# A change to a kernel

A Trainium2 kernel in raw Bass. Each change is traced through the code before it is run; then its result is given, and at the end why.

## The inputs

From the reference program:

~~~python
D_MODEL = 1024
BATCH = 1
SEQ = 256
DEPTH = 2
GRID_W = 64
CTX_LEN = 256
HEAD_DIM = 64
BLOCK = 128
WINDOW = 128
ROPE_BASE = 10000.0
NORM_EPS = 1e-6
NEG_INF = -1e30
N_BRANCH = 4
BRANCH_WIDTH = 256
RW_HEADS = 4
RW_WIDTH = RW_HEADS * HEAD_DIM
RW_DECAY_LORA = 64
RW_AAA_LORA = 64
RW_MV_LORA = 32
RW_GATE_LORA = 128
RW_GN_EPS = 64e-5
SW_HEADS = 4
SW_KV_HEADS = 2
MLA_HEADS = 4
MLA_NOPE = 64
MLA_ROPE = 32
MLA_V = 64
MLA_Q_RANK = 256
MLA_KV_RANK = 128
GA_HEADS = 4
GA_KV_HEADS = 2
D_FF = 3584
N_EXPERTS = 8
TOP_K = 2
D_FF_EXPERT = 3584
MOE_BLOCK = 128
IN_WIDTHS = (4 * RW_WIDTH,
             SW_HEADS * HEAD_DIM, SW_KV_HEADS * HEAD_DIM, SW_KV_HEADS * HEAD_DIM,
             MLA_Q_RANK, MLA_KV_RANK, MLA_ROPE,
             GA_HEADS * HEAD_DIM, GA_KV_HEADS * HEAD_DIM, GA_KV_HEADS * HEAD_DIM,
             N_BRANCH * D_MODEL)
kernel_name = 'hybrid_flow_backbone'
~~~

The reference program's inputs, by name, type and shape:

~~~text
x: float32 [1, 256, 1024]
c: float32 [1, 1024]
ctx: float32 [1, 256, 1024]
c_ctx: float32 [1024]
w_mod: float32 [2, 1024, 6144]
b_mod: float32 [2, 6144]
norm1: float32 [2, 1024]
norm2: float32 [2, 1024]
w_in: float32 [2, 1024, 6560]
w_branch: float32 [2, 4, 256, 1024]
w_out: float32 [2, 1024, 1024]
rw_mu: float32 [2, 2, 1024]
rw_w0: float32 [2, 2, 256]
rw_w1: float32 [2, 2, 256, 64]
rw_w2: float32 [2, 2, 64, 256]
rw_a0: float32 [2, 2, 256]
rw_a1: float32 [2, 2, 256, 64]
rw_a2: float32 [2, 2, 64, 256]
rw_v0: float32 [1, 256]
rw_v1: float32 [1, 256, 32]
rw_v2: float32 [1, 32, 256]
rw_g1: float32 [2, 256, 128]
rw_g2: float32 [2, 128, 256]
rw_k_k: float32 [2, 256]
rw_k_a: float32 [2, 256]
rw_r_k: float32 [2, 256]
rw_ln_w: float32 [2, 256]
rw_ln_b: float32 [2, 256]
sw_sink: float32 [2, 4]
mla_q_norm: float32 [2, 256]
mla_w_uq: float32 [2, 256, 384]
mla_kv_norm: float32 [2, 128]
mla_w_ukv: float32 [2, 128, 512]
ga_q_norm: float32 [2, 64]
ga_k_norm: float32 [2, 64]
ffn_w1: float32 [1, 1024, 3584]
ffn_w3: float32 [1, 1024, 3584]
ffn_w2: float32 [1, 3584, 1024]
moe_router: float32 [1, 1024, 8]
moe_w1: float32 [1, 8, 1024, 3584]
moe_w3: float32 [1, 8, 1024, 3584]
moe_w2: float32 [1, 8, 3584, 1024]
final_norm: float32 [1024]
~~~

## The kernel

This version passes the check below. Parts that the changes do not touch are left out, as marked.

~~~python
import numpy as np
import concourse.bass as bass
from concourse import mybir
from contextlib import ExitStack
P = 128
D = 1024
KD = D // P
CTX = 256
LAT = 256
TOK = CTX + LAT
DEPTH = 2
UW = 2048
UC = UW // KD
RING = 4
MOE_RING = 7
HALF = UW // 2
CH = 128
NCH = TOK // CH
HD = 64
EXPERTS = 8
FF = 3584
FT = FF // P
PAIRS = FF // UC
SLOTS = 128
# ... lines 25 to 30 stand in the diff
LARGEST = BIG_PASSES[0]
# ... lines 32 to 56 left out
_n = 0
# ... lines 58 to 64 stand in the diff
FIRST_CN = CN["heads"]
# ... lines 66 to 110 left out
QC, KC, VC, PTB = 20, 24, 28, 34
# ... lines 112 to 125 left out
        rows, cols = key
# ... lines 127 to 131 left out
    def tick(self, sem, *step):
        by = 1 + self.left_out.pop(sem.name, 0)
        self.count[sem.name] = self.count.get(sem.name, 0) + by
        self.marks[step] = (sem.name, self.count[sem.name])
        return sem, by
# ... lines 137 to 144 left out
def backbone(nc, wstream, small, vecs, consts, router, xin, out, known):
# ... lines 146 to 148 left out
    with ctx:
        def sb(name, shape, dt=F32):
            return ctx.enter_context(nc.sbuf_tensor(name, shape, dt))
        def sem(name):
            return ctx.enter_context(nc.semaphore(name))
# ... lines 154 to 173 left out
        half = sb("half", [P, 2, 2, NCH])
# ... lines 175 to 186 left out
        bank = [ctx.enter_context(nc.psum_tensor(f"bank{i}", [P, TOK], F32)) for i in range(8)]
        unit_loaded = [sem(f"unit_loaded{i}") for i in range(RING)]
        moe_loaded = [sem(f"moe_loaded{i}") for i in range(MOE_RING)]
# ... lines 190 to 194 left out
        products = sem("products")
# ... lines 196 to 198 left out
        tick = book.tick
        by_name = {s.name: s for s in (unit_used, products, vectors, scalars, pooled)}
        def done(*step):
            name, value = book.known.get(step, ("products", 1))
            return by_name[name], value
# ... lines 204 to 207 left out
        def C(name, n=128, at=0):
            return cn[:, CN[name] + at:CN[name] + at + n]
        def S(name, at=0, n=128):
            return sm[:, SM[name] + at:SM[name] + at + n]
        def rows(h):
            return slice(HD * (h % 2), HD * (h % 2) + HD)
# ... lines 214 to 284 left out
        ftm = T(0, 4).rearrange("p a b -> p (a b)").rearrange("p (t d) -> p t d", t=2)
        acc = T(4, 4).rearrange("p a b -> p (a b)").rearrange("p (k t) -> p k t", k=KD)
        def part(name, shape, at):
            return nc.alloc_sbuf_tensor_at(name, shape, F32R, offset=at)
# ... lines 289 to 292 left out
        more = T(25, 12).rearrange("p a b -> p (a b)").rearrange("p (s w) -> p s w", s=MOE_RING - RING)
# ... lines 294 to 299 left out
                   "gates": (split_tiles("h_high_gates", 8), h_low),
# ... lines 301 to 313 left out
        def moe_slot(q):
            s = q % MOE_RING
            r = (DENSE_UNITS + s) % RING
            return (ring[:, r, :], ring_low[:, r, :]) if s < RING else (more[:, s - RING, :], more_low[:, s - RING, :])
# ... lines 318 to 324 left out
        xh = part("tokens_high", [P, KD, SLOTS], tile_at(8))
        xl = part("tokens_low", [P, KD, SLOTS], tile_at(10))
        gh = part("hidden_high", [P, FT, SLOTS], tile_at(14))
        xs = nc.alloc_sbuf_tensor_at("tokens", [P, KD, SMALL], F32, offset=tile_at(8))
        gs = nc.alloc_sbuf_tensor_at("hidden", [P, FT, SMALL], F32, offset=tile_at(14))
        gl = part("hidden_low", [P, FT, SLOTS], hT_at)
        def order_room(name, shape, at, dt=F32):
# ... lines 332 to 335 left out
        count8, place8, room8, more8, until8, since8, left8 = (
# ... lines 337 to 344 left out
        ys = part("y_rows_high", [P, D], tile_at(21))
        yl = part("y_rows_low", [P, D], tile_at(41))
        slot_gate = rs[:, 0:1]
# ... lines 348 to 360 stand in the diff
        by_name.update({s.name: s for s in (more_products, more_scalars, more_vectors)})
        e_products, e_scalars, e_vectors = sem("e_products"), sem("e_scalars"), sem("e_vectors")
        moe_used = sem("moe_used")
        half_out, half_added = sem("half_out"), sem("half_added")
# ... lines 365 to 367 left out
        def in_pass(i, *step):
            name, value = book.known.get(step, ("e_products", 1))
            s = by_name[name]
# ... lines 371 to 376 stand in the diff
            return PAIRS * (i - (sum(b < i for b in BIG_PASSES) if isinstance(i, int) else len(BIG_PASSES)))
# ... lines 378 to 457 left out
        def _(pe):
            def mm(o, lhsT, rhs, first=True, last=True):
                return nc.tensor.matmul(o, lhsT, rhs, start=first, stop=last)
# ... lines 461 to 1214 left out
            mm(bank[6][:, 16:24], C("ones"), picked[:, 0, :], True, False)
# ... lines 1216 to 1248 stand in the diff
                kind = "wide" if wide else "small"
                slots_next = SLOTS if wide_next else SMALL
                to = slice(0, SLOTS if wide else SMALL)
                full = isinstance(i, int) and i == LARGEST
                def here(*step):
                    return in_pass(i, kind, *step)
                def before(*step):
                    return in_pass(i - 1, *step)
# ... lines 1257 to 1289 stand in the diff
                    ins.then_inc(*tick(e_products, kind, "hidden turned", p))
                def scatter_last(g):
                    if g < 2:
                        pe.wait_ge(*before("y kept", g))
                        pe.wait_ge(*before("gathered low" if wide else "gathered kept", g))
# ... lines 1295 to 1323 stand in the diff
                        if not wide and b == 0 and p >= 2:
# ... lines 1325 to 1332 stand in the diff
                    if p == 3:
                        for g in range(2, 4):
                            scatter_last(g)
                    if p == 5:
                        pe.wait_ge(*here("gates picked"))
# ... lines 1338 to 1341 left out
                            ins = nc.tensor.transpose(bank[0][:, t * P:(t + 1) * P], pm[:, 0, t, :], C("ident"))
                        ins.then_inc(*tick(e_products, kind, "gates turned"))
                        if full:
                            pe.wait_ge(*done("more gates picked"))
                            pe.wait_ge(*here("added", 3))
                            for t in range(2):
                                mm(bank[1][:, LAT:LAT + 2], pm2[:, 1, t, :], C("ones", 2), t == 0, t == 1)
                            for t in range(2):
                                ins = nc.tensor.transpose(bank[1][:, t * P:(t + 1) * P], pm2[:, 0, t, :], C("ident"))
# ... lines 1351 to 1373 stand in the diff
                                                   for n in range(2) for c in range(2)])
                    else:
                        by_unit(2 * PAIRS + q,
# ... lines 1377 to 1391 stand in the diff
                    pe.wait_ge(*done("square", ("final",), k))
# ... lines 1393 to 1395 left out
            pe.sem_inc(e_products, per_pass(e_products))
            pe.sem_inc(moe_used, MOE_UNITS)
            pe.wait_ge(*done("first picked"))
# ... lines 1399 to 1405 stand in the diff
                expert_pass(i)
# ... lines 1407 to 1423 left out
        def _(act):
            act.dma_start(cn[:, 0:FIRST_CN], consts[:, 0:FIRST_CN]).then_inc(const_loaded, 16)
            def f(o, i, func, **kw):
                return nc.scalar.activation(o, i, func, **kw)
# ... lines 1428 to 1843 left out
            def expert_pass(i, wide_next=False):
# ... lines 1845 to 1849 left out
                def here(*step):
                    return in_pass(i, kind, *step)
                def before(*step):
                    return in_pass(i - 1, *step)
                def keep(o, src, after, *name):
                    act.wait_ge(*here(*after))
                    f(o, src, ACT.Copy).then_inc(*tick(e_scalars, kind, *name))
# ... lines 1857 to 1871 left out
                def keep_hidden(p):
                    keep((gh if wide else gs)[:, 2 * p:2 * p + 2, :],
                         bank[5 - 3 * (p % 2)][:, 0:LAT].rearrange("p (k t) -> p k t", k=2)[:, :, to], ("hidden turned", p),
                         "hidden kept", p)
# ... lines 1876 to 1880 left out
                def second_half(p):
                    act.wait_ge(*here("spent", 2 * p + 1))
                    if p >= 2:
                        act.wait_ge(*here("hidden", p - 2))
                    f(halves_of[p % 2], bank[3 + p % 2][SMALL:SLOTS, :], ACT.Copy).then_inc(half_out, 1)
                def small_gate(p):
# ... lines 1887 to 1927 stand in the diff
                        keep(ptg[:, :], bank[0][:, 0:LAT], ("gates turned",), "gates kept")
                        if full:
                            act.wait_ge(*done("more gates turned"))
                            f(slot_gate2, bank[1][:, LAT:LAT + 1], ACT.Copy)
                            f(ptg2[:, :], bank[1][:, 0:LAT], ACT.Copy).then_inc(*tick(more_scalars, "more gates kept"))
# ... lines 1933 to 1952 stand in the diff
                        act.wait_ge(*here("spent", MOE_UNITS - 1))
                        for n in range(2):
# ... lines 1955 to 1963 stand in the diff
                pass_end(e_scalars, kind)
            for b in range(2):
                act.wait_ge(*done("first gathered", b))
# ... lines 1967 to 1983 left out
        def _(dve):
# ... lines 1985 to 1990 left out
            def chain(ins):
                fresh[0] += 1
                ins.then_inc(*tick(vectors, "chain", fresh[0]))
                own()
# ... lines 1995 to 2303 left out
                step(vx.tensor_tensor(FG_of[n % 2][:, 0], DD[:, 1], mask("eye64"), ALU.add), "F1", l, n)
# ... lines 2305 to 2350 left out
                step(vx.tensor_tensor(FG_of[n % 2][:, 1], DD[:, 0], mask("eye64"), ALU.add), "G1", l, n)
# ... lines 2352 to 2544 left out
            for l in range(DEPTH):
# ... lines 2546 to 2563 left out
                if l == 0:
                    at = LAYER_START[l]
                    weights_low(at + FFN_AT + 4)
                    def hidden_low(k):
                        dve.wait_ge(*done("hidden high", l, k))
                        step(vx.tensor_tensor(hid_low[:, k, :], T(k), hid_high[:, k % 4, :].bitcast(F32), ALU.subtract),
                             "hidden low", l, k)
# ... lines 2571 to 2575 left out
                        step(vx.tensor_tensor(T(t), T(28 + t % 2), bank[4 + t % 4][:], ALU.mult), "hidden", l, t)
# ... lines 2577 to 2587 left out
                            add_square(("n1", 1), t - 1, slice(0, TOK))
# ... lines 2589 to 2602 stand in the diff
            def slot_parts(wide):
                return [(slice(0, SLOTS), C("iota", SLOTS))] if wide else \
# ... lines 2605 to 2633 left out
            def order_experts():
                vx.memset(over_f[:], 0.0)
                chain(vx.scalar_tensor_tensor(left8[:], count8[:], 8.0, C("lane8", 8), ALU.mult, ALU.subtract))
                chain(vx.tensor_scalar(left8[:, 0:1], left8[:, 0:1], 16.0 * TOK, None, ALU.add))
                chain(vx.tensor_tensor(over8[:], by_rows_of(left8[:], 8), by_columns_of(left8[:], 8), ALU.is_gt))
                chain(vx.reduce_sum(place8[:], over8[:], AX.X))
# ... lines 2640 to 2646 stand in the diff
                for n in (2, 3):
                    chain(vx.scalar_tensor_tensor(more8[:], left8[:], n * SMALL + 0.5, more8[:], ALU.is_gt, ALU.add))
# ... lines 2649 to 2656 left out
                chain(vx.tensor_tensor(chosen[:, 0:n, :], by_rows_of(place8[:], n), by_columns_of(C("place", n), n),
                                       ALU.is_equal))
            def choose_again():
                n, m = EXPERTS - 1, AGAIN + 1
                chain(vx.tensor_tensor(chosen[:, n:n + m, :], by_rows_of(until8[:], m), by_columns_of(C("iota", m), m),
                                       ALU.is_gt))
                chain(vx.tensor_tensor(chosen_of[:, n:n + m, :], by_rows_of(since8[:], m), by_columns_of(C("iota", m), m),
                                       ALU.is_le))
# ... lines 2665 to 2674 left out
                chain(vx.scalar_tensor_tensor(shift_of[:], C("iota", m), float(SMALL), shift_of[:], ALU.mult, ALU.add))
# ... lines 2676 to 2702 left out
            def expert_pass(i, wide_next=False):
                wide = not is_small(i)
                first = isinstance(i, int) and i == 0
                full = isinstance(i, int) and i == LARGEST
                kind = "wide" if wide else "small"
                slots_next = SLOTS if wide_next else SMALL
                book.again(e_vectors)
                def here(*step):
                    return in_pass(i, kind, *step)
                def before(*step):
                    return in_pass(i - 1, *step)
                def low(q):
                    if not wide or not AHEAD <= q < MOE_UNITS:
# ... lines 2716 to 2721 stand in the diff
                    add_rows(g).then_inc(*tick(e_vectors, kind, "added", g))
                def hidden_low(p):
                    if not wide:
                        book.leave_out(e_vectors)
                        return
                    dve.wait_ge(*here("hidden kept", p))
                    vx.tensor_tensor(gl[:, 2 * p:2 * p + 2, :], bank[5 - 3 * (p % 2)][:, 0:LAT].rearrange("p (k t) -> p k t", k=2),
                                     gh[:, 2 * p:2 * p + 2, :].bitcast(F32), ALU.subtract)\
                        .then_inc(*tick(e_vectors, kind, "hidden low", p))
                def hidden(p):
# ... lines 2732 to 2736 left out
                def add_half(p):
                    dve.wait_ge(half_out, small_turn(i) + (p + 1))
                    vx.tensor_tensor(halves_of[p % 2], halves_of[p % 2], bank[3 + p % 2][0:SMALL, :], ALU.add)\
                        .then_inc(half_added, 1)
                def small_hidden(p):
                    dve.wait_ge(*here("silu", p))
                    if p >= 2:
# ... lines 2744 to 2793 stand in the diff
                    if p == 2:
                        pick_gates(i).then_inc(*tick(e_vectors, kind, "gates picked"))
                        if full:
                            pick_more_gates().then_inc(*tick(more_vectors, "more gates picked"))
# ... lines 2798 to 2801 left out
                    if p == 9:
                        dve.wait_ge(*here("gates turned"))
                        pick_tokens(i + 1, wide_next).then_inc(*tick(e_vectors, kind, "tokens picked"))
                        if isinstance(i, int) and i + 1 == LARGEST:
                            pick_more().then_inc(*tick(more_vectors, "more tokens picked"))
                for b in range(2):
                    if not wide_next:
                        book.leave_out(e_vectors)
# ... lines 2810 to 2836 stand in the diff
                    half_of = slice(n * 512, (n + 1) * 512)
                    vx.scalar_tensor_tensor(yl[:, half_of], bank[6 + n][:], slot_gate,
# ... lines 2839 to 2850 stand in the diff
            for i in range(BIG_PASSES[-1] + 1):
# ... lines 2852 to 2877 left out
    def put(tiles):
        nonlocal n
        k, _, w = tiles.shape
        for b in range(2):
            stream[n].reshape(P, 2, KD, P)[:, b, :k, :max(0, min(P, w - b * P))] = tiles[:, :, b * P:b * P + P].transpose(1, 0, 2)
        n += 1
# ... lines 2884 to 2905 left out
        gates = w_in[l].reshape(KD, P, -1)[:, :, 2464:]
# ... lines 2907 to 2936 left out
        wide = e[i, :2 * PAIRS].reshape(PAIRS, 2, P, KD // 2, 2, UC)
# ... lines 2938 to 2976 left out
    tokens = np.concatenate([ctx[0], x[0]], 0)
# ... lines 2978 to 2981 left out
def constants():
    cn = np.zeros((P, NCN), np.float32)
    def put(name, m):
        cn[:m.shape[0], CN[name]:CN[name] + m.shape[1]] = m
# ... lines 2986 to 2997 left out
    put("eye64", np.tile(np.eye(HD), (2, 1)))
# ... lines 2999 to 3011 left out
    put("cos64", np.tile(np.cos(a), (4, 1)))
    put("sin64", np.tile(np.sin(a), (4, 1)))
    put("rot64", np.kron(np.eye(2), turn(HD)))
    a = angles(32)
    put("cos96", np.concatenate([np.ones((HD, LAT)), np.tile(np.cos(a), (2, 1))]))
    put("sin96", np.concatenate([np.zeros((HD, LAT)), np.tile(np.sin(a), (2, 1))]))
# ... lines 3018 to 3023 left out
# ... lines 3024 to 3029 stand in the diff
    put("sel", ((row % 32 == place % 2) & (row // 32 % 2 == place // 2)) * 1.0)
# ... lines 3031 to 3037 left out
    for _ in range(2):
# ... lines 3039 to 3046 left out
~~~

## The check

Each version is built for the chip and then run in the instruction-level simulator with its race detector on. The run must end, and the outputs must be finite and agree with the reference within bounds. A version can fail by a data race, a semaphore race, a deadlock, NaN or inf, wrong values, a read of memory that it has not written, or a refusal by the build. The simulator fills memory that was never written with NaN and refuses most reads of bytes that still belong to an earlier tile.

## Change 1, to the kernel above

~~~diff
--- before.py
+++ after.py
@@ -25,6 +25,7 @@
 MOE_UNITS = 3 * PAIRS
 AHEAD = 3
 SMALL = SLOTS // 2
+MORE = SLOTS // 4
 BIG_PASSES = (1, 3)
 BIG_PLACES = (1, 2)
 PLACE_OF_PASS = (1, 3, 2, 4, 5, 6, 7)
@@ -58,7 +59,7 @@
 for _name, _w in (("ones", 128), ("sel", 4), ("ident", 128), ("heads", 128), ("rot64", 128), ("rot96", 128), ("tri", 128),
                   ("cos64", 256), ("sin64", 256), ("cos96", 256), ("sin96", 256), ("band", 512),
                   ("strict0", 128), ("strict1", 128), ("incl0", 128), ("incl1", 128),
-                  ("near0", 64), ("near1", 64), ("far0", 64), ("far1", 64), ("eye64", 64), ("iota", 256), ("lane8", 8), ("sel8", 8), ("place", 7)):
+                  ("near0", 64), ("near1", 64), ("far0", 64), ("far1", 64), ("eye64", 64), ("iota", 256), ("lane8", 8), ("sel8", 8), ("place", 7), ("fold", MORE)):
     CN[_name] = _n
     _n += _w
 NCN = _n
@@ -348,13 +349,13 @@
         pm = T(23).rearrange("p (g t s) -> p g t s", g=2, t=2)
         ptg = part("slot_rows", [P, LAT], tile_at(24))
         past_layers, past_tables = vfirst_at, (cn_at + 4 * CN["sin64"] + 31) // 32 * 32
-        gh2 = part("more_hidden", [P, FT, SLOTS], past_layers)
-        ptg2 = part("more_slot_rows", [P, LAT], past_layers + 4 * FT * SLOTS)
-        ghid2 = nc.alloc_sbuf_tensor_at("more_ghid", [P, UC], F32, offset=past_layers + 4 * (FT * SLOTS + LAT))
-        x2 = part("more_tokens", [P, KD, SLOTS], past_tables)
-        ys2 = part("more_rows_high", [P, D], past_tables)
-        halves2 = nc.alloc_sbuf_tensor_at("more_halves", [P, 2, UW // KD * 2], F32, offset=past_tables + 4 * D)
-        yl2 = part("more_rows_low", [P, D], past_tables + 4 * D)
+        gh2 = nc.alloc_sbuf_tensor_at("more_hidden", [P, FT, MORE], F32, offset=past_layers)
+        gact2 = nc.alloc_sbuf_tensor_at("more_gact", [P, 2, 2, MORE], F32, offset=past_layers + 4 * FT * MORE)
+        ptg2 = part("more_slot_rows", [P, LAT], past_layers + 4 * (FT + 4) * MORE)
+        ys2 = part("more_rows_high", [P, D // 2], past_layers + 4 * ((FT + 4) * MORE + LAT))
+        yl2 = part("more_rows_low", [P, D // 2], past_layers + 4 * ((FT + 4) * MORE + LAT + D // 2))
+        x2 = nc.alloc_sbuf_tensor_at("more_tokens", [P, KD, MORE], F32, offset=past_tables)
+        halves2 = nc.alloc_sbuf_tensor_at("more_halves", [P, 2, 2 * UC], F32, offset=past_tables + 4 * KD * MORE)
         slot_gate2 = rs[:, 1:2]
         pm2 = T(ROWS).rearrange("p (g t s) -> p g t s", g=2, t=2)
         more_products, more_scalars, more_vectors = sem("more_products"), sem("more_scalars"), sem("more_vectors")
@@ -371,6 +372,8 @@
             return s, (i + 1) * per_pass(s) + value
         BOUNDARY = [(name, b) for name in ("y kept", "gathered kept", "gathered low") for b in range(2)] + \
             [(name, q) for name in ("next high", "next low") for q in range(AHEAD - (name == "next low"))]
+        def more_bank(p):
+            return bank[6 + p % 2 if p else 4]
         def is_small(i):
             return not isinstance(i, int) or i not in BIG_PASSES
         def small_turn(i):
@@ -1216,33 +1219,52 @@
             mm(bank[6][:, 16:24], C("ones"), picked[:, 1, :], False, True).then_inc(*tick(products, "ranks"))
             turn_tokens(0)
             turn_tokens(1)
-            def gather_tokens(b, slots):
+            def gather_tokens(b, slots, apart):
                 for k in range(4):
                     for t in range(2):
-                        ins = mm(bank[b][:, k * slots:(k + 1) * slots], ftm[:, t, (4 * b + k) * P:(4 * b + k + 1) * P],
+                        ins = mm(bank[b * (3 if apart else 1)][:, k * slots:(k + 1) * slots], ftm[:, t, (4 * b + k) * P:(4 * b + k + 1) * P],
                                  pm[:, 0, t, 0:slots], t == 0, t == 1)
                 return ins
             def gather_more():
                 for k in range(KD):
                     for t in range(2):
-                        ins = mm(bank[3][:, k * SMALL:(k + 1) * SMALL], ftm[:, t, k * P:(k + 1) * P], pm2[:, 0, t, 0:SMALL],
+                        ins = mm(bank[1][:, k * MORE:(k + 1) * MORE], ftm[:, t, k * P:(k + 1) * P], pm2[:, 0, t, 0:MORE],
                                  t == 0, t == 1)
                 ins.then_inc(*tick(more_products, "more gathered"))
+            def quarter(g):
+                return slice(g * MORE, (g + 1) * MORE)
+            def more_gate_up(q):
+                p, b = q // 2, q % 2
+                if b == 0 and p >= 3:
+                    pe.wait_ge(*done("more half out", p - 2))
+                for k in range(4):
+                    ins = mm(more_bank(p)[quarter(k), :], x2[:, 4 * b + k, :], moe_slot(q)[0][:, k * TOK:(k + 1) * TOK],
+                             b == 0, b == 1)
+                ins.then_inc(*tick(more_products, "more spent", q))
+            def more_down(q):
+                pe.wait_ge(*done("more hidden", q))
+                for n in range(2):
+                    for c in range(2):
+                        ins = mm(bank[1][quarter(2 * n + c), :], gh2[:, 2 * q + c, :],
+                                 moe_slot(2 * PAIRS + q)[0][:, c * D + n * 512:c * D + n * 512 + 512], q == 0, q == PAIRS - 1)
+                ins.then_inc(*tick(more_products, "more spent", 2 * PAIRS + q))
             def turn_more(p):
-                pe.wait_ge(*done("more hidden", p))
+                pe.wait_ge(*done("more half out", p))
                 if p >= 2:
-                    pe.wait_ge(*done("more hidden low", p - 2))
-                for c in range(2):
-                    ins = nc.tensor.transpose(bank[5 - 3 * (p % 2)][:, LAT + c * P:LAT + (c + 1) * P],
-                                              ghid2[:, c * P:(c + 1) * P], C("ident"))
+                    pe.wait_ge(*in_pass(LARGEST, "wide", "hidden low", p - 2))
+                for j in range(4):
+                    ins = mm(bank[5 - 3 * (p % 2)][:, LAT + j * MORE:LAT + (j + 1) * MORE],
+                             halves2[:, p % 2, j * P:(j + 1) * P], C("fold", MORE))
                 ins.then_inc(*tick(more_products, "more turned", p))
             def scatter_rows(g, more=False):
-                parts = [(ys, ptg), (yl, ptg)] + ([(ys2, ptg2), (yl2, ptg2)] if more else [])
                 for c in range(2):
-                    cols = slice((2 * g + c) * P, (2 * g + c + 1) * P)
-                    for n, (y, rows_at) in enumerate(parts):
-                        ins = mm(bank[g % 2][:, c * LAT:(c + 1) * LAT], y[:, cols], rows_at[:, :], n == 0,
-                                 n == len(parts) - 1)
+                    at = (2 * g + c) * P
+                    half_of, at2 = rows(at // 512), at % 512
+                    parts = [(ys[:, at:at + P], ptg[:, :]), (yl[:, at:at + P], ptg[:, :])]
+                    if more:
+                        parts += [(y[half_of, at2:at2 + P], ptg2[half_of, :]) for y in (ys2, yl2)]
+                    for n, (left, right) in enumerate(parts):
+                        ins = mm(bank[g % 2][:, c * LAT:(c + 1) * LAT], left, right, n == 0, n == len(parts) - 1)
                 return ins
             def expert_pass(i, wide_next=False):
                 wide = not is_small(i)
@@ -1257,33 +1279,45 @@
                 def hidden_ready(p):
                     return here("hidden low" if wide else "hidden kept", p)
                 def small_unit(q, factors):
-                    pe.wait_ge(moe_loaded[q % MOE_RING], i * (16 * MOE_UNITS // MOE_RING) + 16 * (q // MOE_RING + 1))
+                    loaded(q)
                     for o, left, cols, first, last in factors:
                         ins = mm(o, left, moe_slot(q)[0][:, cols], first, last)
                     ins.then_inc(*tick(moe_used, kind, "spent", q))
-                def by_unit(q, factors, low_done, more=(), more_room=()):
+                def by_unit(q, factors, low_done, beside=None):
                     low = moe_slot(q)[1]
                     high = moe_high(q)
                     pe.wait_ge(*(here("high", q) if q >= AHEAD else before("next high", q)))
                     for o, left, cols, first, _ in factors:
                         mm(o, left[0], high[:, cols], first, False)
                         mm(o, left[1], high[:, cols], False, False)
-                    for room_free in more_room:
-                        pe.wait_ge(*room_free)
-                    for o, left, cols, first, _ in more:
-                        mm(o, left, high[:, cols], first, False)
+                    if beside is not None:
+                        beside()
                     pe.wait_ge(*low_done)
                     for o, left, cols, _, last in factors:
                         ins = mm(o, left[0], low[:, cols], False, last)
-                    for o, left, cols, _, last in more:
-                        ins = mm(o, left, low[:, cols], False, last)
                     return ins.then_inc(*tick(moe_used, kind, "spent", q))
+                def loaded(q):
+                    pe.wait_ge(moe_loaded[q % MOE_RING], i * (16 * MOE_UNITS // MOE_RING) + 16 * (q // MOE_RING + 1))
+                def more_ahead(q):
+                    if q < 2 * PAIRS - 2:
+                        loaded(q + 2)
+                        if q + 2 in (2, 4):
+                            pe.wait_ge(*before("y kept", (q + 2) // 2 % 2))
+                        more_gate_up(q + 2)
+                    elif q < MOE_UNITS - 2:
+                        if q == 2 * PAIRS - 2:
+                            pe.wait_ge(*done("more gates kept"))
+                            pe.wait_ge(*here("added", 3))
+                        loaded(q + 2)
+                        more_down(q + 2 - 2 * PAIRS)
                 book.again(moe_used)
                 book.again(e_products)
                 def turn_hidden(p):
                     pe.wait_ge(*here("hidden", p))
                     if p >= 2:
                         pe.wait_ge(*hidden_ready(p - 2))
+                    if full:
+                        pe.wait_ge(*done("more hidden", p))
                     for c in range(2):
                         o, h = bank[5 - 3 * (p % 2)][:, c * P:c * P + to.stop], ghid[to, p % 2, c * P:(c + 1) * P]
                         ins = nc.tensor.transpose(o, h, C("ident")) if wide else mm(o, h, C("ident", SMALL)[to, :])
@@ -1295,29 +1329,28 @@
                     else:
                         pe.wait_ge(*here("added", g - 2))
                     if isinstance(i, int) and i == LARGEST + 1:
-                        pe.wait_ge(*done("more y kept", 1))
+                        pe.wait_ge(*done("more y kept"))
                     scatter_rows(g, isinstance(i, int) and i == LARGEST + 1).then_inc(*tick(e_products, kind, "scattered", g))
                 for p in range(PAIRS):
                     for b in range(2):
                         q = 2 * p + b
                         if q == 0:
                             pe.wait_ge(*before("gathered low" if wide else "gathered kept", 1))
-                            if full:
-                                pe.wait_ge(*done("more tokens low"))
                         if b == 0 and p >= 2:
                             if wide:
                                 pe.wait_ge(*here("hidden", p - 2))
                             else:
                                 pe.wait_ge(half_added, small_turn(i) + (p - 1))
+                        if full and q == 2:
+                            pe.wait_ge(*done("more half out", 0))
                         if wide:
                             by_unit(q, [(bank[3 + p % 2][:], (xh[:, 4 * b + k, :], xl[:, 4 * b + k, :]),
                                          slice(k * TOK, (k + 1) * TOK), b == 0 and k == 0, b == 1 and k == 3)
                                         for k in range(4)],
                                     here("low", q) if q >= AHEAD - 1 else before("next low", q),
-                                    [(bank[6 + p % 2][:], x2[:, 4 * b + k, :], slice(k * TOK, (k + 1) * TOK),
-                                      b == 0 and k == 0, b == 1 and k == 3) for k in range(4)] if full else (),
-                                    () if not full or b else
-                                    [done("more half added", p - 2) if p >= 2 else before("y kept", p)])
+                                    (lambda: more_ahead(q)) if full else None)
+                            if full and b == 0:
+                                turn_more(p)
                         else:
                             small_unit(q, [(bank[3 + p % 2][rows(k), :], xs[:, 4 * b + k, :], slice(k * TOK, (k + 1) * TOK),
                                             b == 0 and k < 2, b == 1 and k >= 2) for k in range(4)])
@@ -1325,8 +1358,6 @@
                             turn_hidden(p - 2)
                     if wide and p or p == PAIRS - 1:
                         turn_hidden(p - 1)
-                    if full and p:
-                        turn_more(p - 1)
                     if p == 1:
                         for g in range(2):
                             scatter_last(g)
@@ -1351,23 +1382,24 @@
                             ins.then_inc(*tick(more_products, "more gates turned"))
                 pe.wait_ge(*here("tokens picked"))
                 for b in range(2):
-                    pe.wait_ge(*(here("added", 3) if b else here("gates kept")))
-                    if full and b:
-                        pe.wait_ge(*done("more gates kept"))
-                    gather_tokens(b, slots_next).then_inc(*tick(e_products, kind, "gathered", b))
+                    if b == 0:
+                        pe.wait_ge(*here("gates kept"))
+                    elif wide:
+                        pe.wait_ge(*here("hidden", PAIRS - 2))
+                    else:
+                        pe.wait_ge(half_added, small_turn(i) + (PAIRS - 1))
+                    gather_tokens(b, slots_next, True).then_inc(*tick(e_products, kind, "gathered", b))
                 if isinstance(i, int) and i + 1 == LARGEST:
                     pe.wait_ge(*done("more tokens picked"))
+                    pe.wait_ge(*here("added", 3))
                     gather_more()
                 for q in range(PAIRS):
                     if q == 0:
                         pe.wait_ge(*hidden_ready(PAIRS - 5))
                         if full:
-                            pe.wait_ge(*done("more hidden low", PAIRS - 5))
-                            pe.wait_ge(*done("more half added", PAIRS - 1))
+                            pe.wait_ge(*done("more half out", PAIRS - 1))
                     if q >= PAIRS - 4:
                         pe.wait_ge(*hidden_ready(q))
-                        if full:
-                            pe.wait_ge(*done("more hidden low", q))
                     if not wide:
                         small_unit(2 * PAIRS + q, [(bank[6 + n][rows(c), :], gs[:, 2 * q + c, :],
                                                     slice(c * D + n * 512, c * D + n * 512 + 512), q == 0, q == PAIRS - 1)
@@ -1377,15 +1409,15 @@
                                 [(bank[6 + n][:], (gh[:, 2 * q + c, :], gl[:, 2 * q + c, :]),
                                   slice(c * D + n * 512, c * D + n * 512 + 512), q == 0 and c == 0, q == PAIRS - 1 and c == 1)
                                  for c in range(2) for n in range(2)],
-                                here("low", 2 * PAIRS + q),
-                                [(bank[n][:], gh2[:, 2 * q + c, :],
-                                  slice(c * D + n * 512, c * D + n * 512 + 512), q == 0 and c == 0, q == PAIRS - 1 and c == 1)
-                                 for c in range(2) for n in range(2)] if full else (),
-                                [here("gathered low" if wide_next else "gathered kept", b) for b in range(2)] if full and q == 0 else ())
+                                here("low", 2 * PAIRS + q), (lambda: more_ahead(2 * PAIRS + q)) if full else None)
                     if q == LAST_TURN:
                         turn_hidden(PAIRS - 1)
-                        if full:
-                            turn_more(PAIRS - 1)
+                if isinstance(i, int) and i + 1 == LARGEST:
+                    pe.wait_ge(half_added, small_turn(i) + PAIRS)
+                    pe.wait_ge(*done("more tokens kept"))
+                    for q in range(2):
+                        pe.wait_ge(moe_loaded[q], (i + 1) * (16 * MOE_UNITS // MOE_RING) + 16)
+                        more_gate_up(q)
                 pass_end(e_products, kind)
             def final_sums(some):
                 for k in some:
@@ -1399,7 +1431,7 @@
             for b in range(2):
                 for t in range(2):
                     pe.wait_ge(*done("tokens kept", 2 * t + b))
-                gather_tokens(b, SMALL).then_inc(*tick(products, "first gathered", b))
+                gather_tokens(b, SMALL, False).then_inc(*tick(products, "first gathered", b))
             for i in range(BIG_PASSES[-1] + 1):
                 expert_pass(i, i + 1 in BIG_PASSES)
             with pe.Fori(BIG_PASSES[-1] + 1, EXPERTS) as i:
@@ -1887,41 +1919,36 @@
                     act.wait_ge(half_added, small_turn(i) + (p + 1))
                     f(gact[to, p % 2, :], halves_of[p % 2][:, 0:UC], ACT.Silu).then_inc(*tick(e_scalars, kind, "silu", p))
                 def more_half(p):
+                    act.wait_ge(*done("more spent", 2 * p + 1))
+                    if p >= 2:
+                        act.wait_ge(*done("more turned", p - 2))
+                    f(halves2[:, p % 2, :], more_bank(p)[:], ACT.Copy).then_inc(*tick(more_scalars, "more half out", p))
+                def more_gate(p):
+                    act.wait_ge(*done("more turned", p))
                     if p >= 2:
                         act.wait_ge(*done("more hidden", p - 2))
-                    f(halves2[0:SMALL, p % 2, :], bank[6 + p % 2][SMALL:SLOTS, :], ACT.Copy)\
-                        .then_inc(*tick(more_scalars, "more half out", p))
-                def more_gate(p):
-                    act.wait_ge(*done("more half added", p))
-                    f(halves2[0:SMALL, p % 2, 0:UC], halves2[0:SMALL, p % 2, 0:UC], ACT.Silu)\
-                        .then_inc(*tick(more_scalars, "more silu", p))
-                def keep_more(p):
-                    act.wait_ge(*done("more turned", p))
-                    f(gh2[:, 2 * p:2 * p + 2, 0:SMALL],
-                      bank[5 - 3 * (p % 2)][:, LAT:TOK].rearrange("p (k t) -> p k t", k=2)[:, :, 0:SMALL], ACT.Copy)\
-                        .then_inc(*tick(more_scalars, "more hidden kept", p))
+                    f(gact2[:, p % 2, :, :], bank[5 - 3 * (p % 2)][:, LAT:LAT + 2 * MORE].rearrange("p (c t) -> p c t", c=2),
+                      ACT.Silu).then_inc(*tick(more_scalars, "more silu", p))
                 f(es[:, 2:3], V("eps"), ACT.Silu)
                 for p in range(PAIRS):
+                    if full:
+                        more_half(p)
                     high(2 * p + AHEAD)
                     if wide:
+                        if full:
+                            more_gate(p)
                         gate(p)
-                        if full:
-                            more_half(p)
                     else:
                         if p >= 2:
                             keep_hidden(p - 2)
                         second_half(p)
+                    if wide and p:
+                        keep_hidden(p - 1)
                     high(2 * p + AHEAD + 1)
                     if not wide:
                         small_gate(p)
-                    if full:
-                        more_gate(p)
-                    if full and p:
-                        act.wait_ge(*done("more turned", p - 1))
-                    if wide and p or p == PAIRS - 1:
+                    if not wide and p == PAIRS - 1:
                         keep_hidden(p - 1)
-                    if full and p:
-                        keep_more(p - 1)
                     if p == 5:
                         act.wait_ge(*here("gates turned"))
                         f(slot_gate, bank[0][:, LAT:LAT + 1], ACT.Copy)
@@ -1933,20 +1960,16 @@
                 for b in range(2):
                     slots_next = SLOTS if wide_next else SMALL
                     act.wait_ge(*here("spent", 2 * PAIRS - 1))
-                    keep((xh if wide_next else xs)[:, 4 * b:4 * b + 4, :], bank[b][:, 0:4 * slots_next].rearrange("p (k t) -> p k t", k=4), ("gathered", b),
+                    keep((xh if wide_next else xs)[:, 4 * b:4 * b + 4, :], bank[3 * b][:, 0:4 * slots_next].rearrange("p (k t) -> p k t", k=4), ("gathered", b),
                          "gathered kept", b)
                 if isinstance(i, int) and i + 1 == LARGEST:
                     act.wait_ge(*done("more gathered"))
-                    f(x2[:, :, 0:SMALL], bank[3][:].rearrange("p (k t) -> p k t", k=KD), ACT.Copy)\
+                    f(x2[:, :, :], bank[1][:, 0:KD * MORE].rearrange("p (k t) -> p k t", k=KD), ACT.Copy)\
                         .then_inc(*tick(more_scalars, "more tokens kept"))
                 for q in range(2 * PAIRS + AHEAD, MOE_UNITS):
                     high(q)
                     if q == 2 * PAIRS + AHEAD + LAST_TURN:
-                        if full:
-                            act.wait_ge(*done("more turned", PAIRS - 1))
                         keep_hidden(PAIRS - 1)
-                        if full:
-                            keep_more(PAIRS - 1)
                 for q in range(AHEAD):
                     if q == AHEAD - 1:
                         act.wait_ge(*here("gates kept"))
@@ -1955,9 +1978,7 @@
                             f(ys[:, n * 512:(n + 1) * 512], bank[6 + n][:], ACT.Copy, scale=slot_gate)\
                                 .then_inc(*tick(e_scalars, kind, "y high", n))
                         if full:
-                            for n in range(2):
-                                f(ys2[:, n * 512:(n + 1) * 512], bank[n][:], ACT.Copy, scale=slot_gate2)\
-                                    .then_inc(*tick(more_scalars, "more y high", n))
+                            f(ys2[:, :], bank[1][:], ACT.Copy, scale=slot_gate2).then_inc(*tick(more_scalars, "more y high"))
                     next_high(q)
                 act.wait_ge(*(here("next high", AHEAD - 1) if wide_next else here("y high", 1)))
                 f(es[:, 3:4], V("eps"), ACT.Copy).then_inc(*tick(e_scalars, kind, "pass left"))
@@ -2589,14 +2610,14 @@
                     weights_low(LAYER_START[1] + 1)
             def pick_more():
                 for t in range(2):
-                    for at in (0, SMALL):
-                        ins = vx.tensor_scalar(pm2[:, 0, t, at:at + SMALL], C("iota", SMALL, SLOTS),
+                    for at in range(0, SLOTS, MORE):
+                        ins = vx.tensor_scalar(pm2[:, 0, t, at:at + MORE], C("iota", MORE, SLOTS),
                                                pass_rank[:, t, LARGEST:LARGEST + 1], None, ALU.is_equal)
                 return ins
             def pick_more_gates():
                 for t in range(2):
-                    for at in (0, SMALL):
-                        ins = vx.tensor_scalar(pm2[:, 1, t, at:at + SMALL], C("iota", SMALL, SLOTS),
+                    for at in range(0, SLOTS, MORE):
+                        ins = vx.tensor_scalar(pm2[:, 1, t, at:at + MORE], C("iota", MORE, SLOTS),
                                                pass_rank[:, t, LARGEST:LARGEST + 1], pass_gate[:, t, LARGEST:LARGEST + 1],
                                                ALU.is_equal, ALU.mult)
                 return ins
@@ -2640,7 +2661,7 @@
             def rooms():
                 chain(vx.tensor_scalar(room8[:], place8[:], BIG_PLACES[0] - 0.5, float(SLOTS - SMALL), ALU.is_gt, ALU.mult))
                 chain(vx.scalar_tensor_tensor(room8[:], place8[:], BIG_PLACES[-1] + 0.5, room8[:], ALU.is_lt, ALU.mult))
-                chain(vx.tensor_scalar(more8[:], place8[:], float(BIG_PLACES[0]), float(SMALL), ALU.is_equal, ALU.mult))
+                chain(vx.tensor_scalar(more8[:], place8[:], float(BIG_PLACES[0]), float(MORE), ALU.is_equal, ALU.mult))
                 chain(vx.tensor_tensor(room8[:], room8[:], more8[:], ALU.add))
                 chain(vx.tensor_tensor(left8[:], count8[:], room8[:], ALU.subtract))
                 chain(vx.tensor_scalar(more8[:], left8[:], SMALL + 0.5, None, ALU.is_gt))
@@ -2716,6 +2737,8 @@
                         book.leave_out(e_vectors)
                         return
                     dve.wait_ge(*here("high", q))
+                    if full:
+                        dve.wait_ge(*done("more spent", q))
                     rest(q).then_inc(*tick(e_vectors, kind, "low", q))
                 def add_last(g):
                     dve.wait_ge(*here("scattered", g))
@@ -2744,50 +2767,35 @@
                         dve.wait_ge(*here("hidden turned", p - 2))
                     vx.tensor_tensor(ghid[0:SMALL, p % 2, :], gact[0:SMALL, p % 2, :], halves_of[p % 2][:, UC:2 * UC],
                                      ALU.mult).then_inc(*tick(e_vectors, kind, "hidden", p))
-                def add_more(p):
-                    dve.wait_ge(*done("more half out", p))
-                    vx.tensor_tensor(halves2[0:SMALL, p % 2, :], halves2[0:SMALL, p % 2, :], bank[6 + p % 2][0:SMALL, :],
-                                     ALU.add).then_inc(*tick(more_vectors, "more half added", p))
                 def more_hidden(p):
                     dve.wait_ge(*done("more silu", p))
-                    if p:
-                        dve.wait_ge(*done("more turned", p - 1))
-                    vx.tensor_tensor(ghid2[0:SMALL, :], halves2[0:SMALL, p % 2, 0:UC], halves2[0:SMALL, p % 2, UC:2 * UC],
+                    vx.tensor_tensor(gh2[:, 2 * p:2 * p + 2, :], gact2[:, p % 2, :, :],
+                                     bank[5 - 3 * (p % 2)][:, LAT + 2 * MORE:LAT + 4 * MORE].rearrange("p (c t) -> p c t", c=2),
                                      ALU.mult).then_inc(*tick(more_vectors, "more hidden", p))
-                def more_hidden_low(p):
-                    dve.wait_ge(*done("more hidden kept", p))
-                    vx.tensor_tensor(gh2[:, 2 * p:2 * p + 2, SMALL:SLOTS],
-                                     bank[5 - 3 * (p % 2)][:, LAT:TOK].rearrange("p (k t) -> p k t", k=2)[:, :, 0:SMALL],
-                                     gh2[:, 2 * p:2 * p + 2, 0:SMALL].bitcast(F32), ALU.subtract)\
-                        .then_inc(*tick(more_vectors, "more hidden low", p))
-                if full:
-                    vx.memset(ghid2[SMALL:SLOTS, :], 0.0)
                 if wide:
                     dve.wait_ge(*before("next high", AHEAD - 1))
+                    if full:
+                        dve.wait_ge(*done("more spent", AHEAD - 1))
                     rest(AHEAD - 1).then_inc(*tick(e_vectors, kind, "low", AHEAD - 1))
                 else:
                     book.leave_out(e_vectors)
                 for p in range(PAIRS):
                     low(2 * p + AHEAD)
                     if wide:
+                        if full:
+                            more_hidden(p)
                         hidden(p)
-                        if full:
-                            add_more(p)
                     else:
                         if p >= 2:
                             hidden_low(p - 2)
                         add_half(p)
+                    if wide and p:
+                        hidden_low(p - 1)
                     low(2 * p + AHEAD + 1)
                     if not wide:
                         small_hidden(p)
-                    if full and p:
-                        dve.wait_ge(*done("more hidden kept", p - 1))
-                    if wide and p or p == PAIRS - 1:
+                    if not wide and p == PAIRS - 1:
                         hidden_low(p - 1)
-                    if full:
-                        if p:
-                            more_hidden_low(p - 1)
-                        more_hidden(p)
                     if p in (1, 3):
                         add_last(p - 1)
                         add_last(p)
@@ -2810,27 +2818,20 @@
                         continue
                     dve.wait_ge(*here("gathered kept", b))
                     dve.wait_ge(*here("hidden", PAIRS - 1))
-                    vx.tensor_tensor(xl[:, 4 * b:4 * b + 4, :], bank[b][:].rearrange("p (k t) -> p k t", k=4),
+                    vx.tensor_tensor(xl[:, 4 * b:4 * b + 4, :], bank[3 * b][:].rearrange("p (k t) -> p k t", k=4),
                                      xh[:, 4 * b:4 * b + 4, :].bitcast(F32), ALU.subtract)\
                         .then_inc(*tick(e_vectors, kind, "gathered low", b))
-                if isinstance(i, int) and i + 1 == LARGEST:
-                    dve.wait_ge(*done("more tokens kept"))
-                    vx.tensor_tensor(x2[:, :, SMALL:SLOTS], bank[3][:].rearrange("p (k t) -> p k t", k=KD),
-                                     x2[:, :, 0:SMALL].bitcast(F32), ALU.subtract)\
-                        .then_inc(*tick(more_vectors, "more tokens low"))
                 for q in range(2 * PAIRS + AHEAD, MOE_UNITS):
                     low(q)
                     if q == 2 * PAIRS + AHEAD + LAST_TURN:
-                        if full:
-                            dve.wait_ge(*done("more hidden kept", PAIRS - 1))
                         hidden_low(PAIRS - 1)
-                        if full:
-                            more_hidden_low(PAIRS - 1)
                 for q in range(AHEAD - 1):
                     if not wide_next:
                         book.leave_out(e_vectors)
                         continue
                     dve.wait_ge(*here("next high", q))
+                    if isinstance(i, int) and i + 1 == LARGEST:
+                        dve.wait_ge(*done("more spent", q))
                     rest(q).then_inc(*tick(e_vectors, kind, "next low", q))
                 for n in range(2):
                     dve.wait_ge(*here("y high", n))
@@ -2839,12 +2840,9 @@
                                             ys[:, half_of].bitcast(F32), ALU.mult, ALU.subtract)\
                         .then_inc(*tick(e_vectors, kind, "y kept", n))
                 if full:
-                    for n in range(2):
-                        dve.wait_ge(*done("more y high", n))
-                        half_of = slice(n * 512, (n + 1) * 512)
-                        vx.scalar_tensor_tensor(yl2[:, half_of], bank[n][:], slot_gate2,
-                                                ys2[:, half_of].bitcast(F32), ALU.mult, ALU.subtract)\
-                            .then_inc(*tick(more_vectors, "more y kept", n))
+                    dve.wait_ge(*done("more y high"))
+                    vx.scalar_tensor_tensor(yl2[:, :], bank[1][:], slot_gate2, ys2[:, :].bitcast(F32), ALU.mult,
+                                            ALU.subtract).then_inc(*tick(more_vectors, "more y kept"))
                 dve.wait_ge(*here("y kept", 1))
                 vx.memset(mx[:, 3:4], 0.0)
                 pass_end(e_vectors, kind)
@@ -3024,6 +3022,7 @@
     put("band", np.concatenate([band[:P], band[P:]], 1))
     put("iota", np.tile(np.arange(256.0), (P, 1)))
     put("sel8", (row % 32 == np.arange(8)[None, :]) * 1.0)
+    put("fold", np.tile(np.eye(MORE), (P // MORE, 1)))
     put("place", np.tile(np.array(PLACE_OF_PASS, np.float64), (P, 1)))
     put("lane8", np.tile(np.arange(8.0), (P, 1)))
     place = np.arange(4)[None, :]
~~~

### Trace

1. The hunks, in order.
- `MORE = SLOTS // 4` = 32, and constant "fold" of 32 columns.
- Overlay buffers: `gh2`, `gact2`, `ptg2`, `ys2`, `yl2` after `past_layers`; `x2`, `halves2` after `past_tables`.
- `more_bank(p)`: bank 4 for p=0, else 6 + p%2.
- PE: gather takes `apart` (bank 3 for b=1); `gather_more` into bank 1; new `quarter`, `more_gate_up`, `more_down`; rewritten `turn_more`, split `scatter_rows`.
- PE pass: `by_unit` calls `beside`; `more_ahead` runs two units ahead; waits change at turns, gathers, unit 2 and pass end.
- ACT: rewritten `more_half`, `more_gate`; `keep_hidden` moves ahead of the second `high`.
- DVE: one-hots repeat every 32, room uses MORE, `low` and "next low" wait "more spent", rewritten `more_hidden`, one `yl2`.
- `put("fold", ...)`.

2. Memory. From "sin64" to "iota" the table has 3·256 + 512 + 4·128 + 4·64 + 64 = 2112 columns, 8448 B. `x2` is 4·8·32 = 1024 B and `halves2` 4·2·512 = 4096 B: 5120 B plus rounding below 32 B. Neither "iota" nor "fold" (last in the list) is covered. After `past_layers`: 3584 + 512 + 1024 + 2048 + 2048 = 9216 B, against 16384 B before. The constants grow by 128 B per partition; the full total cannot be formed from the printed lines.

3. Arithmetic of the quarters. `more_gate_up(q)` puts chunk 4b+k into partitions 32k..32k+31, start at b=0, stop at b=1. Does a start in quarter 1 wipe quarter 0? The Trainium skill's PSUM page says a first matmul clears bits only in the 32-partition quadrants written, so no. M=32 at 0/32/64/96 is a legal column tile, and different column tiles may share a bank.
`turn_more` multiplies `halves2[:, p % 2, j*P:(j+1)*P]` (K=128, M=128) by "fold" [128, 32]. With row r equal to eye row r%32, this sums the four quarters. j=0,1 are gate, j=2,3 up, landing at LAT and LAT+64, as `more_gate` and `more_hidden` read them.

4. Down and scatter. `more_down` puts (n, c) at partitions 32(2n+c). Rows 0–63 hold columns 0–511 and rows 64–127 columns 512–1023, with c left unsummed. `scatter_rows` picks `rows(at // 512)`, at2 = at%512, and contracts 64 rows against `ptg2`, whose one-hots repeat every 32 because `pick_more` writes `range(0, SLOTS, MORE)`. The contraction adds c. The gate column repeats likewise, and the PE order within each c is full rows, then one half twice. Shapes agree.

5. Operand rules. `more_hidden` has one PSUM input (the bank) and one SBUF input; `yl2` reads bank 1 and `ys2`. `x2`, `gh2` are F32 beside raw `moe_slot(q)[0]`, the same pairing as `xs`, `gs`; `halves2` and "fold" are both fp32.

6. Start of the side stream. At the end of pass 0, `half_added` reaching PAIRS means p=13, bank 4, is read out. Then `more tokens kept`, then `moe_loaded[q]` at 96+16 = 112, then units 0 and 1 into bank 4. In pass 1, unit 2 would write bank 4 for the main product; `if full and q == 2: pe.wait_ge(*done("more half out", 0))` guards it. Unit 2's side product goes to bank 7 after "y kept" 1, unit 4's to bank 6 after "y kept" 0; unit 6 waits "more half out" 1 for bank 7.

7. Can `rest` destroy raw weights that the side stream still needs? Where the low part is stored is not printed, but `low(q)`, `rest(AHEAD - 1)` and "next low" for units 0 and 1 all wait "more spent", q. The side names run 0..27 and 2·PAIRS+q = 28..41, so every q has its tick.

8. Does that wait form a cycle? First trip: `by_unit(0)` reaches `beside` before its `low_done`, issues unit 2, and DVE's rest(2) proceeds. Then turn_more(0) needs ACT's more_half(0), which needs unit 1, spent earlier. by_unit(1) issues unit 3, releasing low(3).
Middle, p=6: by_unit(12) issues unit 14 after "more half out" 5; its low(12) came in DVE trip 4, which needed unit 12's side product from by_unit(10). turn_more(6) needs more_half(6), which needs unit 13 from by_unit(11), and hidden low 4, in DVE trip 5 before low(14). ACT then needs more turned 6, spent 13 and turned 5, all in PE pair 6. No reverse edge.

9. DVE blocks in trip p at low(2p+4) until by_unit(2p+2). Does PE need something behind it? PE pair 3 waits added 0 and 1, behind low(6), released by by_unit(4) in pair 2. "gates picked" at pair 5 is behind low(8), released in pair 3; added 3 is behind low(10), released in pair 4. Fine.
Last trips: low(29) needs more_down(1) at by_unit(27); low(30) needs more_down(2) at by_unit(28). Between those PE needs hidden 12, hidden low 10, more hidden 12, hidden low 9 and "more half out" 13; the last needs unit 27, issued in by_unit(25). more_down(13) comes at by_unit(39), after DVE trip 13. No deadlock.

10. Banks 2 and 5. turn_more(p) writes after hidden low p-2; DVE issued more_hidden(p-2) earlier in queue order. turn_hidden(p) waits "more hidden", p, so the PE write does not meet the gate or up read. ACT's `more_gate` and DVE's read are ordered by "more silu". `halves2` is protected by more turned p-2, `gact2` by more hidden p-2.

11. Bank 3 for the gather: a wide pass waits hidden 12, a small one a count of 13 in `half_added`, so p=12 is read. The next pass's unit 0 waits gathered low 1 or gathered kept 1.
Removing "added 3" from the gather: could the next scatter overwrite bank 1 early? `before("y kept", g)` is still waited, and that DVE increment follows add_last(3) in one queue.
Bank 1 otherwise: gather_more waits added 3; more_down waits "more gates kept" and added 3; pass 2's scatter waits "more y kept". Main down into banks 6 and 7 waits more half out 13.

12. Capacity for place 1 falls from 64+64+64 to 64+64+32. `rooms` and both pickers use MORE, with offsets 128..159 inside the 256-wide iota. Remaining tokens enter `left8`, and `n * SMALL + 0.5` counts extra passes; the lines mapping them are left out, so only consistency can be claimed.

13. Weighing. No certain fault was found. The riskiest new access is the side product reading raw weights two units ahead of DVE's rest; `dve.wait_ge(*done("more spent", q))` closes it. Residual risk lies in unseen overflow lines and space. The forecast is a pass.

Verdict before the run: it passes the check (chance of passing: 77 in 100).

### Result

The version passed the check. It also gave the right result on a Trainium2 chip.

## Why change 1 passed

A near version failed with a data race:

~~~text
PsumBankConflict: PSUM bank conflict (core 0): DVE READ(bank5) and the earlier PE WRITE(bank5) both use PSUM bank 5, partitions 0-31, and nothing orders them: the earlier instruction is PE instruction #10309 and engine DVE is only synchronized with PE instructions through #10301.
Prior Instruction I-15142 :  PE Matmult out=[dt.float32@bank5_set+352:[[512, 128], [1, 32]]] in=[dt.float32@cn_set+3419:[[3451, 128], [1, 32]], dt.float32@more_halves_96_set+384:[[1024, 128], [1, 128]]] start_tensor_calc=True stop_tensor_calc=True tile_size=(128, 128) tile_position=(0, 0)  update:S[more_products]++1
[cut]
~~~

From that version to this one (the hunks that bear on the fault; 11 others are left out):

~~~diff
--- before.py
+++ after.py
@@ -1252,5 +1252,5 @@
                 pe.wait_ge(*done("more half out", p))
                 if p >= 2:
-                    pe.wait_ge(*done("more hidden", p - 2))
+                    pe.wait_ge(*in_pass(LARGEST, "wide", "hidden low", p - 2))
                 for j in range(4):
                     ins = mm(bank[5 - 3 * (p % 2)][:, LAT + j * MORE:LAT + (j + 1) * MORE],
@@ -1939,8 +1943,10 @@
                             keep_hidden(p - 2)
                         second_half(p)
+                    if wide and p:
+                        keep_hidden(p - 1)
                     high(2 * p + AHEAD + 1)
                     if not wide:
                         small_gate(p)
-                    if wide and p or p == PAIRS - 1:
+                    if not wide and p == PAIRS - 1:
                         keep_hidden(p - 1)
                     if p == 5:
@@ -2784,8 +2790,10 @@
                             hidden_low(p - 2)
                         add_half(p)
+                    if wide and p:
+                        hidden_low(p - 1)
                     low(2 * p + AHEAD + 1)
                     if not wide:
                         small_hidden(p)
-                    if wide and p or p == PAIRS - 1:
+                    if not wide and p == PAIRS - 1:
                         hidden_low(p - 1)
                     if p in (1, 3):
~~~

The easiest place to break was banks 2 and 5, which the main and side streams share. Main transposes fill columns from 0 and `turn_more` fills columns from LAT = 256. Different columns do not help: the Trainium skill's PSUM page says two engines on one bank and quadrant collide at any address.

In the near version `turn_more(p)` waited, besides `done("more half out", p)`, only for `done("more hidden", p - 2)`. DVE issues `more_hidden(p-2)` in trip p-2, but `hidden_low(p-2)`, which reads columns 0:LAT of the same bank, only in trip p-1. PE could therefore write before that read.

The message fits. Offset 352 is 256 + 3·32, the j=3 product; `more_halves` offset 384 is 3·128, so p is even and the bank is 5. The part printed here does not name the DVE instruction. `more_hidden(p-2)` is what the write waited for, `more_hidden(p)` is ordered after the write by "more turned" and "more silu", and `hidden_low(p)` comes after a later PE transpose; that leaves `hidden_low(p-2)`.

This version waits `in_pass(LARGEST, "wide", "hidden low", p - 2)`. `hidden_low` itself waits "hidden kept", so the ACT read is covered too, and `more_hidden(p-2)` stands earlier in DVE's FIFO. `keep_hidden(p - 1)` and `hidden_low(p - 1)` also moved ahead of the second `high` and `low`, so the awaited tick no longer sits behind them.

The trace in hindsight. Step 10 decided it: "turn_more(p) writes after hidden low p-2" names the very wait that the near version lacked. The recounts hold: 2112 columns and 8448 B, 5120 B and 9216 B for the overlays, 96+16 = 112, `more_down(13)` at unit 39, and low(12) in DVE trip 4. The pass settles the deadlock question of steps 8 and 9 and the space left open in step 2. Step 12 rested on left-out overflow lines, and step 7 on the unprinted place of the low parts; the right result on the chip supports both for this input only. Step 2 did not show that the overlaid tables are dead by then; the run found no harm.

To carry over. When a second stream's matmuls are put into spare columns of a PSUM bank in use, check that each new write waits for the last reader, on every engine, of the whole bank in the quadrants it writes, not only for the last reader of its own columns.
